# A change to a kernel

A Trainium2 kernel in raw Bass. Each change is traced through the code before it is run; then its result is given, and at the end why.

## The inputs

From the reference program:

~~~python
D_MODEL = 1024
BATCH = 1
SEQ = 512
DEPTH = 2
CTX_LEN = 256
GRID_W = 64
N_POOL_GROUPS = 4
POOL_GROUP = 128
POOL_WIDTH = N_POOL_GROUPS * POOL_GROUP
POOL_WINDOWS = (2, 4, 8, 16)
GLA_HEADS = 4
GLA_DK = 64
GLA_DV = 128
GLA_KW = GLA_HEADS * GLA_DK
GLA_VW = GLA_HEADS * GLA_DV
GATE_RANK = 16
GATE_TAU = 16.0
CHUNK = 64
D_FF = 2816
N_MOD = 9
EPS = 1e-6
OFF_K = 0
OFF_V = OFF_K + GLA_KW
OFF_AF = OFF_V + GLA_VW
OFF_AB = OFF_AF + GATE_RANK
OFF_Q = OFF_AB + GATE_RANK
OFF_R = OFF_Q + GLA_KW
OFF_POOL = OFF_R + GLA_VW
OFF_GP = OFF_POOL + POOL_WIDTH
OFF_GG = OFF_GP + D_MODEL
IN_COLS = OFF_GG + D_MODEL
kernel_name = "hybrid_pool_gla_macaron_dit"
_drawn_inputs = setup_inputs
def setup_inputs(seed: int = 0) -> dict:
    key = jax.random.key(seed)
    ks = jax.random.split(key, 24)
    f32 = jnp.float32
    L = DEPTH
    def nrm(k, shape, fan):
        return jax.random.normal(k, shape, f32) * (fan ** -0.5)
    def near_one(k, shape):
        return 1.0 + 0.02 * jax.random.normal(k, shape, f32)
    def small(k, shape, s):
        return s * jax.random.normal(k, shape, f32)
    return {
        "x": jax.random.normal(ks[0], (BATCH, SEQ, D_MODEL), f32),
        "c": jax.random.normal(ks[1], (BATCH, D_MODEL), f32),
        "ctx": jax.random.normal(ks[2], (BATCH, CTX_LEN, D_MODEL), f32),
        "c_ctx": jax.random.normal(ks[3], (D_MODEL,), f32),
        "w_mod": nrm(ks[4], (L, D_MODEL, N_MOD * D_MODEL), D_MODEL),
        "b_mod": small(ks[5], (L, N_MOD * D_MODEL), 0.02),
        "norm_w": near_one(ks[6], (L, 3, D_MODEL)),
        "ffn1_up": nrm(ks[7], (L, D_MODEL, 2 * D_FF), D_MODEL),
        "ffn1_down": nrm(ks[8], (L, D_FF, D_MODEL), D_FF),
        "w_in": nrm(ks[9], (L, D_MODEL, IN_COLS), D_MODEL),
        "w_af_up": nrm(ks[10], (L, GATE_RANK, GLA_KW), GATE_RANK),
        "b_af": small(ks[11], (L, GLA_KW), 0.1),
        "w_ab_up": nrm(ks[12], (L, GATE_RANK, GLA_KW), GATE_RANK),
        "b_ab": small(ks[13], (L, GLA_KW), 0.1),
        "gla_norm_w": near_one(ks[14], (L, GLA_DV)),
        "pool_w": nrm(ks[15], (L, N_POOL_GROUPS, POOL_GROUP, POOL_GROUP), POOL_GROUP),
        "pool_scale": near_one(ks[16], (L, POOL_WIDTH)),
        "w_br_pool": nrm(ks[17], (L, POOL_WIDTH, D_MODEL), POOL_WIDTH),
        "w_br_gla": nrm(ks[18], (L, GLA_VW, D_MODEL), GLA_VW),
        "w_out": nrm(ks[19], (L, D_MODEL, D_MODEL), D_MODEL),
        "ffn2_up": nrm(ks[20], (L, D_MODEL, 2 * D_FF), D_MODEL),
        "ffn2_down": nrm(ks[21], (L, D_FF, D_MODEL), D_FF),
        "final_norm_w": near_one(ks[22], (D_MODEL,)),
    }
def setup_inputs(seed=0):
    import zlib
    import numpy as np
    out = dict(_drawn_inputs(seed))
    spreads = {}
    factors = {'b_af': 3.124, 'b_ab': 3.597, 'gla_norm_w': 8.0, 'pool_scale': 6.014, 'final_norm_w': 2.82}
    for name, (base, spread) in spreads.items():
        noise = np.random.default_rng([zlib.crc32(name.encode()), seed]).standard_normal(out[name].shape)
        drawn = base * np.exp(spread * noise) if base else spread * noise
        out[name] = __import__('jax').numpy.asarray(drawn.astype(out[name].dtype))
    for name, factor in factors.items():
        out[name] = (out[name] * factor).astype(out[name].dtype)
    return out
~~~

## The kernel

This version passes the check below. Parts that the changes do not touch are left out, as marked.

~~~python
from contextlib import ExitStack
import numpy as np
import concourse.bass as bass
from concourse import mybir
P = 128
D = 1024
SEQ = 512
CTX = 256
NT = SEQ + CTX
DEPTH = 2
GRID_W = 64
GRID_H = SEQ // GRID_W
WINDOWS = (2, 4, 8, 16)
HEADS = 4
DK = 64
DV = 128
KW = HEADS * DK
# ... lines 18 to 37 left out
MODC = N_MOD * DC
# ... lines 39 to 45 left out
JOB_COLS = 2 * 2 * P // BLK
# ... lines 47 to 103 left out
    two = lambda what, off, i: [(what, off + (2 * i + s) * P, P, 2 * i + s) for s in range(2)]
    return [two("k", OFF_K, 0), [("a", OFF_AF, 2 * RANK, 0)], two("q", OFF_Q, 0), two("v", OFF_V, 0), two("v", OFF_V, 1)]
def fill_units():
    two = lambda what, off: [(what, off + i * P, P, i) for i in range(4)]
# ... lines 108 to 120 left out
def gla_slot(l, kind, pr=0, i=0):
# ... lines 122 to 140 left out
def build(nc, t):
    plan = make_plan()
    ctx = ExitStack()
    def sem(name):
        return ctx.enter_context(nc.semaphore(name))
    def sb(name, shape, dt=F32):
        return ctx.enter_context(nc.sbuf_tensor(name, shape, dt))
# ... lines 148 to 155 left out
    masks = sb("masks", [P, 2, 2 * P], U8)
# ... lines 157 to 162 left out
    class Layout:
        def __init__(self):
            self.stack, self.n = ExitStack(), 0
        def __call__(self, name, shape, dt=F32):
            return self.stack.enter_context(nc.sbuf_tensor(name, shape, dt))
# ... lines 168 to 214 left out
    qbd = lay("qbd", [P, 2, 2, NT])
# ... lines 216 to 220 left out
    kt = lay("kt", [P, 2, NT])
    att = lay("att", [P, 2, 2 * P])
# ... lines 223 to 249 left out
    ps = ctx.enter_context(nc.psum_tensor("ps", [P, 8 * 512], F32))
    def bank(b, c0=0, n=512):
        return ps[:, 512 * b + c0:512 * b + c0 + n]
    def pair_ps(b, s, part, rows=P):
        t0, n = part
        c = 512 * (3 * b + s) if t0 == 0 else 512 * (3 * b + 2) + CTX * s
        return ps[0:rows, c:c + n]
# ... lines 257 to 314 left out
    prep_ready = sem("prep_ready")
# ... lines 316 to 321 left out
    att_ready = sem("att_ready")
# ... lines 323 to 357 left out
    def at_least(eng, s, value):
        if not isinstance(value, int) or value > 0:
            eng.wait_ge(s, value)
# ... lines 361 to 363 left out
    def first_mod_ps(j):
        b = FIRST_BANKS[(j - VEC_JOBS) // 2]
        return ps[0:2, 512 * b + 2 * P * (j % 2):512 * b + 2 * P * (j % 2 + 1)]
    class Steps:
        def __init__(self, eng, s):
            self.eng, self.s, self.n = eng, s, 0
        def link(self, ins):
            self.n += 1
            ins.then_inc(self.s, 1)
            self.eng.wait_ge(self.s, self.n)
# ... lines 374 to 387 left out
    def following(ph):
        nxt = plan[plan.index(ph) + 1]
        return nxt, {"proj": 1}.get(nxt["kind"], 2 * nxt["ffn"])
    def norm_parts(nxt):
        before = plan[plan.index(nxt) - 1] if nxt is not plan[0] else nxt
# ... lines 393 to 412 left out
    def fill_ps(j, part):
        return bank((3, 5)[j % 2]) if part[0] == 0 else bank(7 if j == FILL - 1 else (4, 2)[j % 2], 0, CTX)
# ... lines 415 to 423 left out
    def jobs_pending(ph):
        before = plan[plan.index(ph) - 1] if ph is not plan[0] else ph
        return before if before["jobs"] and ph is not plan[0] else None
    def batches_before(ph):
        return sum(1 for p in plan[:plan.index(ph)] if p["jobs"])
# ... lines 429 to 445 left out
                    job, g = UNIT_JOBS[unit - u0]
                    if job == "z":
                        z_products(pe, l, p0, g)
                    else:
                        transpose_v(pe, l, p0, g)
                unit += 1
    def z_products(pe, l, p0, g):
        pr, d = g // 2, g % 2
        at_least(pe, misc_free, MISC * l + g)
        pe.wait_ge(pair_free, p0 + 2)
        pe.wait_ge(s_mix, 16 * 4 * (l + 1))
        for t0, c in BOTH:
            mm = nc.tensor.matmul(ps[:, 3072 + t0:3072 + t0 + c], wup[0:2 * RANK, d, pr * P:(pr + 1) * P],
                                  alow[0:2 * RANK, t0:t0 + c], start=True, stop=True)
        mm.then_inc(misc_ready, 1)
    def transpose_v(pe, l, p0, g):
        pe.wait_ge(misc_free, MISC * l + 4 + g)
        pe.wait_ge(pair_free, p0 + 4 + g // 2)
        for b in range(NBLK):
            mm = nc.tensor.transpose(bank(6, b * P, P), vf[:, g % 2, b * P:(b + 1) * P], ident[:])
        mm.then_inc(misc_ready, 1)
    def pool_ps(g):
        return 3 if g % 2 == 0 else 5
    def pool_products(pe, l, p0, g):
        if g == 0:
            pe.wait_ge(fill_free, (FILL - 1) * (l + 1))
        if g == 1:
            pe.wait_ge(pair_free, p0)
        pe.wait_ge(pooled, 4 * l + g + 1)
        pe.wait_ge(s_poolw, 16 * (l + 1))
        pe.wait_ge(misc_free, MISC * l + 8 + max(0, g - 1))
        for t0, c in parts_of("proj", l, "u"):
            mm = nc.tensor.matmul(ps[:, 512 * pool_ps(g) + t0:512 * pool_ps(g) + t0 + c], poolw[:, g, :],
                                  u[:, g, t0:t0 + c], start=True, stop=True)
        mm.then_inc(misc_ready, 1)
    def fill_tensor(pe, l, u0, p0, unit_products):
        gla = gla_tensor(pe, l, p0)
        due = next(gla)
        def between(slot):
            nonlocal due
            while due <= slot:
                due = next(gla, NEVER)
        for j, (what, _, _, _) in enumerate(fill_units()):
            unit = u0 + AHEAD + j
            if j < 2:
                pe.wait_ge(pair_free, p0 + 4 + j)
            else:
                pe.wait_ge(fill_free, (FILL - 1) * l + j - 1)
            outs = [(pt, fill_ps(j, pt)) for pt in parts_of("proj", l, what)]
            mm = unit_products(unit, unit % 2, DC, hhi, hlo, outs, None, lambda slot: between(SLOTS * j + slot))
            mm.then_inc(w_used, 1)
        between(NEVER - 1)
    def o_before(l, pr):
        return 2 * sum(blocks(i) for i in range(l)) + pr * blocks(l)
    def kend(pr):
        return bsum[:, 0:2, :] if pr else kend0
    def kend_bank(pr, i):
        return 1 if pr else (0, 1, 6, 7)[i]
    def gla_tensor(pe, l, p0):
        nb = blocks(l)
        def transpose_kend(pr, i):
            d, half = KEND_ORDER[i]
            pe.wait_ge(kend_ready, 4 * l + 2 * pr + d + 1)
            if pr:
                pe.wait_ge(kpad_ready, 8 * l + 4 * pr + i)
            for b in range(NBLK // 2):
                t0 = (3 * half + b) * P
                mm = nc.tensor.transpose(bank(kend_bank(pr, i), b * P, P), kend(pr)[:, d, t0:t0 + P], ident[:])
            mm.then_inc(kend_t, 1)
        def kv_products(pr, s):
            kv0 = (2 * l + pr) * KV_STEPS
            at_least(pe, kv_used, kv0 + s - 1)
            for d, order in enumerate((FWD, BWD)):
                c = order[s]
                for h in range(2):
                    r = slice(h * DK, (h + 1) * DK)
                    mm = nc.tensor.matmul(bank(s % 2, d * DV, DV)[r], kpad[:, d, c // 2, c % 2, r],
                                          vt[:, c // 2, (2 * pr + h) * DV:(2 * pr + h + 1) * DV], start=True, stop=True)
            mm.then_inc(kv_ready, 1)
        def scores(pr, b):
            ob = o_before(l, pr)
            at_least(pe, att_ready, ob + b - 1)
# ... lines 528 to 535 stand in the diff
            pe.wait_ge(att_ready, ob + b + 1)
            at_least(pe, o_used, ob + b)
            o = bank(0, 0, 2 * P)
            terms = [(o[:, h * P:(h + 1) * P], vt[:, b, (2 * pr + h) * DV:(2 * pr + h + 1) * DV],
                      att[:, b % 2, h * P:(h + 1) * P]) for h in range(2)]
            for half in range(2):
                c = 2 * b + half
                for d, order in enumerate((FWD, BWD)):
                    if c != order[0]:
                        terms.append((o.rearrange("p (h c) -> p h c", h=2)[:, :, half * CHUNK:(half + 1) * CHUNK],
                                      states[:, d, c, :],
                                      qbd[:, d, :, c * CHUNK:(c + 1) * CHUNK]))
            for n, (out, lhsT, rhs) in enumerate(terms):
                mm = nc.tensor.matmul(out, lhsT, rhs, start=(n == 0), stop=(n == len(terms) - 1),
                                      skip_group_check=True)
            mm.then_inc(o_ready, 1)
        def variances(h):
            pe.wait_ge(osq_ready, 4 * l + h + 1)
            for b in range(nb):
                mm = nc.tensor.matmul(bank(1, h * NBLK + b, 1), osq[:, h, b * P:(b + 1) * P], ones[:, 0:1],
                                      start=True, stop=True)
            if h == HEADS - 1:
                mm.then_inc(ovar_ready, 1)
        for i in range(4):
            yield gla_slot(l, "kend", 0, i)
            if i == 0:
                pe.wait_ge(pair_free, p0 + 5)
            if i == 2:
                pe.wait_ge(misc_free, MISC * l + 6)
            transpose_kend(0, i)
        for pr in range(2):
            for s in range(KV_STEPS):
                yield gla_slot(l, "kv", pr, s)
                if s == 0:
                    pe.wait_ge(kpad_ready, 8 * l + 4 * pr + 2)
                    pe.wait_ge(misc_free, MISC * l + 6 + 2 * pr)
                    pe.wait_ge(kpad_zero, l + 1)
                    at_least(pe, o_used, o_before(l, pr))
                if s == 2:
                    pe.wait_ge(kpad_ready, 8 * l + 4 * pr + 4)
                kv_products(pr, s)
                if pr == 0 and s in (2, 3):
                    transpose_v(pe, l, p0, s)
                if s in ((4, 5), (7, 9))[pr]:
                    if pr == 0 and s == 4:
                        pe.wait_ge(misc_free, MISC * l + 8)
                    scores(pr, ((4, 5), (7, 9))[pr].index(s))
            for b in range(nb):
                yield gla_slot(l, "o", pr, b)
                if b == 0:
                    pe.wait_ge(kv_used, (2 * l + pr + 1) * KV_STEPS)
                outputs(pr, b)
                if b + 2 < nb:
                    yield gla_slot(l, "o", pr, b + 0.5)
                    scores(pr, b + 2)
                for i in range(4):
                    if pr == 0 and b <= 1 + i / 2 < b + 1:
                        yield gla_slot(l, "kend", 1, i)
                        transpose_kend(1, i)
                if pr == 1 and b in (2, 3):
                    yield gla_slot(l, "var", 1, b - 2)
                    variances(b - 2)
        for h in (2, 3):
            yield gla_slot(l, "var", 1, h)
            variances(h)
    def onorm_ps(h, buf):
        c = 3072 if h in (0, 3) else 1536 * (1 - buf) + NT * (h - 1)
        return ps[:, c:c + NT]
    def onorm_tensor(pe, l, buf, heads):
        pe.wait_ge(orec_ready, l + 1)
        for h in heads:
            if h == 3:
                pe.wait_ge(oy_ready, 4 * l + 1)
            for b in range(blocks(l)):
                mm = nc.tensor.transpose(onorm_ps(h, buf)[:, b * P:(b + 1) * P],
                                         tok[:, h * NBLK + b:h * NBLK + b + 1].to_broadcast([P, P]), ident[:])
            mm.then_inc(obc_ready, 1)
    def gates_steps(pe, l, p0, buf, unit, slot):
        if unit == 0 and slot in (1, 4, 7, 10):
            pool_products(pe, l, p0, (1, 4, 7, 10).index(slot))
        if unit == 1 and slot == 1:
            pe.wait_ge(misc_free, MISC * (l + 1))
            onorm_tensor(pe, l, buf, (0, 1, 2))
        if unit == 1 and slot == 9:
            onorm_tensor(pe, l, buf, (3,))
    def w_load_count(unit, slot4):
        return 4 * unit + (16 - 4 * slot4)
    def proj_scalar(act, steps, l, u0, p0, split_hi):
        unit = 0
        for n, units in enumerate(proj_pairs()):
            buf = (p0 + n) % 2
            for s, (what, _, _, _) in enumerate(units):
                if unit:
                    split_hi(u0 + unit + 1, (u0 + unit + 1) % 4, (u0 + unit + 1) % 2)
                if what in "ka" and s == len(units) - 1:
                    act.wait_ge(w_used, u0 + unit + 1)
                    act.wait_ge(pair_free, p0 + n)
                    for i, (_, _, m, idx) in enumerate(units):
                        for pt in parts_of("proj", l, what):
                            t0, c = pt
                            dst = alow[0:m, t0:t0 + c] if what == "a" else kq[:, idx, t0:t0 + c]
                            ins = nc.scalar.activation(dst, pair_ps(buf, i, pt, m), ACT.Copy)
                    ins.then_inc(pair_free, 1)
                job, g = UNIT_JOBS.get(unit, ("", 0))
                if job == "z":
                    row = (ROW_BAF, ROW_BAB)[g % 2] + g // 2
                    act.wait_ge(misc_ready, MISC * l + g + 1)
                    at_least(act, b_ready, 4 * l + g)
                    nc.scalar.activation(z[:, 0, :], ps[:, 3072:3072 + NT], ACT.Abs,
                                         bias=vecs[:, l, row:row + 1]).then_inc(z_abs, 1)
                    act.wait_ge(z_abs, 4 * l + g + 1)
                    if g == 0:
                        nc.scalar.preload_act_table_set("natural_log_exp_and_others")
                    steps.link(nc.scalar.activation(z[:, 0, :], z[:, 0, :], ACT.Exp, scale=-1.0))
                    nc.scalar.activation(z[:, 0, :], z[:, 0, :], ACT.Ln, bias=1.0).then_inc(z_log, 1)
                unit += 1
    def gla_scalar(act, steps, l, u0, p0, split_hi):
        nb = blocks(l)
        c = nb * P
        fill, done = fill_units(), 0
        def fill_to(slot):
            nonlocal done
            while done < FILL and SLOTS * (done + 1) + 1 <= slot:
                j = done
                unit = u0 + AHEAD + j + 2
                split_hi(unit, unit % 4, unit % 2)
                what, _, _, idx = fill[j]
# ... lines 663 to 678 left out
        def key_factors(pr):
            for d in range(2):
                nc.scalar.activation(kt[:, d, :], bsum[:, 2 * pr + d, :], ACT.Exp, scale=-1.0 / TAU).then_inc(ekt_ready, 1)
        def query_factors(pr):
            for d in range(2):
                for h in range(2):
                    r = slice(h * DK, (h + 1) * DK)
                    ins = nc.scalar.activation(qbd[r, d, h, 0:c], bsum[r, 2 * pr + d, 0:c], ACT.Exp, scale=1.0 / TAU)
                ins.then_inc(eq_ready, 1)
        def pad_kend(pr, i):
            d, half = KEND_ORDER[i]
            act.wait_ge(kend_t, 8 * l + 4 * pr + i + 1)
            src = bank(kend_bank(pr, i), 0, NT // 2).rearrange("p (b n) -> p b n", b=NBLK // 2)
            blk = slice(3 * half, 3 * half + 3)
# ... lines 693 to 708 left out
        for pr in range(2):
            ob = o_before(l, pr)
            for b in range(nb):
# ... lines 712 to 716 left out
                act.wait_ge(o_ready, ob + b + 1)
                nc.scalar.activation(kq[:, pr:pr + 3:2, b * P:(b + 1) * P],
                                     bank(0, 0, 2 * P).rearrange("p (h n) -> p h n", h=2), ACT.Copy).then_inc(o_used, 1)
# ... lines 720 to 722 left out
                if pr == 1 and b == 0:
                    act.wait_ge(o_used, ob)
# ... lines 725 to 734 left out
        src = bank(1, 0, HEADS * NBLK).rearrange("p (h b) -> p h b", h=HEADS)[:, :, 0:nb]
# ... lines 736 to 738 left out
    def gates_ahead_scalar(act, l, split_branch):
        c = blocks(l) * P
        for g in range(4):
            act.wait_ge(misc_ready, MISC * l + 9 + g)
            nc.scalar.activation(yphi[:, g * NT:g * NT + c], ps[:, 512 * pool_ps(g):512 * pool_ps(g) + c], ACT.Copy,
# ... lines 744 to 751 left out
    def proj_vector(dve, steps, l, u0, p0, split_lo):
        nc.vector.memset(wup[:], 0.0).then_inc(set_up, 1)
        unit = 0
        for n, units in enumerate(proj_pairs()):
            buf = (p0 + n) % 2
            for s, (what, _, _, idx) in enumerate(units):
# ... lines 758 to 762 left out
                if what in "qv" and s == len(units) - 1:
                    dve.wait_ge(w_used, u0 + unit + 1)
                    dve.wait_ge(pair_free, p0 + n)
                    if what == "v":
                        at_least(dve, misc_ready, MISC * l + 3 + idx)
                    for i, (_, _, m, k) in enumerate(units):
                        for pt in parts_of("proj", l, what):
                            t0, c = pt
                            dst = kq[:, 2 + k, t0:t0 + c] if what == "q" else vf[:, i, t0:t0 + c]
                            ins = nc.vector.tensor_scalar(dst, pair_ps(buf, i, pt), DK ** -0.5 if what == "q" else 1.0,
                                                          None, ALU.mult)
                    ins.then_inc(pair_free, 1)
                job, g = UNIT_JOBS.get(unit, ("", 0))
                if job == "z":
                    d = g % 2
                    row = (ROW_BAF, ROW_BAB)[d] + g // 2
                    dve.wait_ge(z_abs, 4 * l + g + 1)
                    nc.vector.tensor_scalar(z[:, 1, :], ps[:, 3072:3072 + NT], vecs[:, l, row:row + 1], 0.0,
                                            ALU.add, ALU.min).then_inc(misc_free, 1)
                    dve.wait_ge(z_log, 4 * l + g + 1)
                    dve.wait_ge(misc_free, MISC * l + g + 1)
                    steps.link(nc.vector.tensor_tensor(z[:, 1, :], z[:, 1, :], z[:, 0, :], ALU.subtract))
                    if g == 0:
                        dve.wait_ge(s_mix, 16 * 4 * (l + 1))
                    if d == 0:
                        nc.vector.tensor_tensor_scan(bsum[:, g, :], reset[:], z[:, 1, :], 0.0, ALU.mult,
                                                     ALU.add).then_inc(b_ready, 1)
                    else:
                        steps.link(nc.vector.tensor_tensor_scan(z[:, 2, :], reset[:], z[:, 1, :], 0.0, ALU.mult, ALU.add))
                        zc = z[:, 2, :].rearrange("p (n c) -> p n c", c=CHUNK)
                        steps.link(nc.vector.tensor_tensor(
                            z[:, 0, :].rearrange("p (n c) -> p n c", c=CHUNK),
                            zc[:, :, CHUNK - 1:CHUNK].to_broadcast([P, NCH, CHUNK]), zc, ALU.subtract))
                        nc.vector.tensor_tensor(bsum[:, g, :], z[:, 0, :], z[:, 1, :], ALU.add).then_inc(b_ready, 1)
                elif job == "vt":
                    if g == 0:
                        to_end(dve, l, 0)
                    else:
                        scale_kend(dve, l, 0)
                    copy_v(dve, l, g)
                unit += 1
    def copy_v(dve, l, g):
        dve.wait_ge(misc_ready, MISC * l + 5 + g)
        nc.vector.tensor_copy(vt[:, :, g * DV:(g + 1) * DV],
                              bank(6, 0, NT).rearrange("p (b n) -> p b n", b=NBLK)).then_inc(misc_free, 1)
    def to_end(dve, l, pr):
        dve.wait_ge(b_ready, 4 * l + 2 * pr + 2)
        if pr:
            dve.wait_ge(eq_ready, 4 * l + 2)
        for d in range(2):
            b = bsum[:, 2 * pr + d, :].rearrange("p (n c) -> p n c", c=CHUNK)
            e = (CHUNK - 1, 0)[d]
            nc.vector.tensor_tensor(kend(pr)[:, d, :].rearrange("p (n c) -> p n c", c=CHUNK),
                                    b[:, :, e:e + 1].to_broadcast([P, NCH, CHUNK]), b, ALU.subtract).then_inc(d_ready, 1)
    def scale_kend(dve, l, pr):
        for d in range(2):
            dve.wait_ge(eend_ready, 4 * l + 2 * pr + d + 1)
            nc.vector.tensor_tensor(kend(pr)[:, d, :], kq[:, pr, :], kend(pr)[:, d, :], ALU.mult).then_inc(kend_ready, 1)
    def scale_queries(dve, l, pr, d, h):
        c = blocks(l) * P
        dve.wait_ge(eq_ready, 4 * l + 2 * pr + d + 1)
        r = slice(h * DK, (h + 1) * DK)
        ins = nc.vector.tensor_tensor(qbd[r, d, h, 0:c], kq[r, 2 + pr, 0:c], qbd[r, d, h, 0:c], ALU.mult)
        if h:
            ins.then_inc(prep_ready, 1)
    def gla_vector(dve, steps, l, u0, split_lo):
        nb = blocks(l)
        done = 0
        def fill_to(slot):
            nonlocal done
            while done < FILL and SLOTS * (done + 1) + 1 <= slot:
                unit = u0 + AHEAD + done + 2
                split_lo(unit, unit % 4, unit % 2)
                done += 1
        def scale_keys(pr, d):
            dve.wait_ge(ekt_ready, 4 * l + 2 * pr + d + 1)
            nc.vector.tensor_tensor(kt[:, d, :], kq[:, pr, :], kt[:, d, :], ALU.mult)
        def mask_scores(pr, b):
            ob = o_before(l, pr)
            dve.wait_ge(s_ready, ob + b + 1)
            at_least(dve, o_ready, ob + b - 1)
            steps.link(nc.vector.copy_predicated(att[:, b % 2, :], masks[:, 0, :], bank(6 + b % 2, 0, 2 * P)))
            nc.vector.copy_predicated(att[:, b % 2, :], masks[:, 1, :],
                                      bank(6 + b % 2, 2 * P, 2 * P)).then_inc(att_ready, 1)
        def state_step(pr, s):
            kv0 = (2 * l + pr) * KV_STEPS
            dve.wait_ge(kv_ready, kv0 + s + 1)
            if s:
                dve.wait_ge(kv_used, kv0 + s)
            for d, order in enumerate((FWD, BWD)):
                ch, nxt = order[s], order[s + 1]
                kv = bank(s % 2, d * DV, DV)
                if s == 0:
                    ins = nc.vector.tensor_copy(states[:, d, nxt, :], kv)
                else:
                    ins = nc.vector.scalar_tensor_tensor(
                        out=states[:, d, nxt, :], in0=states[:, d, ch, :], scalar=dec[:, d, ch:ch + 1],
                        in1=kv, op0=ALU.mult, op1=ALU.add)
            ins.then_inc(kv_used, 1)
        unit = u0 + AHEAD + 1
        split_lo(unit, unit % 4, unit % 2)
        scale_keys(0, 0)
        scale_queries(dve, l, 0, 1, 0)
        scale_queries(dve, l, 0, 1, 1)
        dve.wait_ge(dec_ready, 2 * l + 1)
        for s in range(KV_STEPS):
            fill_to(gla_slot(l, "kv", 0, s))
            state_step(0, s)
            if s == 1:
                scale_keys(0, 1)
            if s in (2, 3):
                copy_v(dve, l, s)
            if s in (5, 6):
                mask_scores(0, s - 5)
        to_end(dve, l, 1)
        for b in range(2, nb):
            fill_to(gla_slot(l, "o", 0, b - 1.5))
            mask_scores(0, b)
            if b == 2:
                scale_kend(dve, l, 1)
        fill_to(gla_slot(l, "o", 0, nb - 1))
        dve.wait_ge(o_ready, o_before(l, 0) + nb)
        dve.wait_ge(dec_ready, 2 * l + 2)
        for s in range(KV_STEPS):
            fill_to(gla_slot(l, "kv", 1, s))
            state_step(1, s)
            if s in (1, 2):
                scale_keys(1, s - 1)
            if 3 <= s <= 6:
                scale_queries(dve, l, 1, (s - 3) // 2, (s - 3) % 2)
            if s == 8:
                mask_scores(1, 0)
        mask_scores(1, 1)
        for b in range(2, nb):
            fill_to(gla_slot(l, "o", 1, b - 1.5))
            mask_scores(1, b)
        fill_to(gla_slot(l, "var", 1, HEADS - 1))
        dve.wait_ge(ostd_ready, l + 1)
        v = tok[:].rearrange("p (h b) -> p h b", h=HEADS)[:, :, 0:nb]
        nc.vector.reciprocal(v, v).then_inc(orec_ready, 1)
        fill_to(NEVER)
    def gates_ahead_vector(dve, l, buf, split_branch):
        c = blocks(l) * P
        for g in range(4):
            dve.wait_ge(yp_hi, 4 * l + g + 1)
            nc.vector.scalar_tensor_tensor(
                out=yplo[:, g * NT:g * NT + c], in0=ps[:, 512 * pool_ps(g):512 * pool_ps(g) + c],
                scalar=vecs[:, l, ROW_PS + g:ROW_PS + g + 1], in1=yphi[:, g * NT:g * NT + c].bitcast(F32),
                op0=ALU.mult, op1=ALU.subtract).then_inc(misc_free, 1)
        split_branch()
        for h in range(HEADS):
            dve.wait_ge(obc_ready, 4 * l + (1, 3, 3, 4)[h])
            dve.wait_ge(oscaled, 4 * l + h + 1)
            nc.vector.scalar_tensor_tensor(
                out=kq[:, h // 2 + 2 * (h % 2), 0:c], in0=onorm_ps(h, buf)[:, 0:c], scalar=vecs[:, l, ROW_GN:ROW_GN + 1],
                in1=bsum[:, h, 0:c], op0=ALU.mult, op1=ALU.mult).then_inc(oy_ready, 1)
            if h:
                split_output(dve, l, h - 1, c)
        split_output(dve, l, HEADS - 1, c)
    def split_output(dve, l, h, c):
        dve.wait_ge(yghi_ready, 4 * l + h + 1)
        nc.vector.tensor_tensor(yglo[:, h * NT:h * NT + c], kq[:, h // 2 + 2 * (h % 2), 0:c],
                                yghi[:, h * NT:h * NT + c].bitcast(F32), ALU.subtract).then_inc(yg_ready, 1)
    with ctx:
        block = ctx.enter_context(nc.Block())
        @block.sync
        def _(sp):
            wm = [t["w_mod"][l].rearrange("(c p) n -> p c n", p=P) for l in range(DEPTH)]
            def load_mod(job, layer, buf, unit):
                at_least(sp, w_used, unit)
                if isinstance(job, int) and job < START_JOBS + 2:
                    sp.wait_ge(mod_done, START_JOBS)
                else:
                    sp.wait_ge(mod_step, DC * 2 * (job - START_JOBS - 1))
                sp.dma_start(modraw[:, buf], wm[layer][:, :, ds((job - layer * MODJ) * 2 * P, 2 * P)]
                             ).then_inc(mod_loaded[buf], 16)
            def load_unit(unit, slot, src, k, cols=P):
                at_least(sp, lo_split, unit - 3)
                sp.dma_start(wraw[:, slot, 0:k, 0:cols], src).then_inc(w_loaded[slot], 16)
            for l in range(DEPTH):
                for name, row in (("b_mod", ROW_BMOD), ("norm_w", ROW_NORM), ("b_af", ROW_BAF),
                                  ("b_ab", ROW_BAB), ("gla_norm_w", ROW_GN), ("pool_scale", ROW_PS)):
                    src = t[name][l]
                    src = src.rearrange("a (r q) -> (a r) q", q=P) if len(src.shape) == 2 else \
                        src.rearrange("(r q) -> r q", q=P)
                    sp.dma_start(vrow[row:row + src.shape[0], l, :], src).then_inc(s_rows, 16)
            sp.dma_start(vrow[ROW_X1:ROW_X1 + DC, 0, :], t["c"][0].rearrange("(r q) -> r q", q=P)).then_inc(s_rows, 16)
            sp.dma_start(vrow[ROW_X2:ROW_X2 + DC, 0, :], t["c_ctx"].rearrange("(r q) -> r q", q=P)).then_inc(s_rows, 16)
            sp.dma_start(vrow[ROW_X1:ROW_X1 + DC, 1, :], t["final_norm_w"].rearrange("(r q) -> r q", q=P)).then_inc(s_rows, 16)
            for j in FIRST_ORDER:
                sp.dma_start(first_mod_columns(j), wm[0][:, :, j * 2 * P:(j + 1) * 2 * P]).then_inc(first_loaded[j], 16)
            for ph in plan:
                l, kind, u0, j0 = ph["layer"], ph["kind"], ph["unit"], ph["job"]
                f0, fk = THIRDS[ph["third"]]
# ... lines 957 to 1012 left out
        def _(pe):
# ... lines 1014 to 1059 left out
            def norm_sum(parts, used, squares):
                blocks_in = [b for pt in parts for b in part_blocks(pt)]
                pe.wait_ge(sq_used, used)
                for j in range(SQ_ADDED - 1, DC):
                    if j >= SQ_ADDED:
                        pe.wait_ge(sq_ready, squares - DC + j + 1)
                    for b in blocks_in:
                        src = (ssq if j < SQ_ADDED else sq[:, j % 2])[:, b * P:(b + 1) * P]
                        mm = nc.tensor.matmul(bank(7, 256 + b, 1), src, ones[:, 0:1],
# ... lines 1069 to 1073 left out
            def norm_spread(n, parts, jobs):
                pe.wait_ge(mod_done, jobs)
                pe.wait_ge(rec_ready, n + 1)
                for pt in parts:
                    for b in part_blocks(pt):
                        mm = nc.tensor.transpose(bank(6, b * P, P), tok[:, b:b + 1].to_broadcast([P, P]), ident[:])
                mm.then_inc(bc_ready, 1)
            def mod_sums(ph):
                n0, n1 = jobs_of(ph)
                pe.wait_ge(mod_reduced, n1 - START_JOBS)
                at = plan.index(ph) % 2, n0 - ph["job"], n1 - ph["job"]
                for q in range(P // BLK):
                    mm = nc.tensor.matmul(bank(6, 0, 4 * (n1 - n0))[BLK * q:BLK * (q + 1)], fold[:],
                                          mred[:, at[0], at[1]:at[2], q:JOB_COLS:P // BLK], start=True, stop=True)
# ... lines 1088 to 1090 left out
            for l in range(DEPTH):
                mm = nc.tensor.transpose(bank(7, l * P, ROWS[l]), vrow[0:ROWS[l], l, :], ident[0:ROWS[l], 0:ROWS[l]])
# ... lines 1093 to 1095 left out
            for j in range(DC):
                at_least(pe, xt_used, j - 1)
                for b in range(NBLK):
                    mm = nc.tensor.transpose(bank(2 * (j % 2), b * P, P), xrow[:, b, j * P:(j + 1) * P], ident[:])
# ... lines 1100 to 1111 left out
            def transpose_first_mod(i):
                pe.wait_ge(first_row, i + 1)
                for b in range(4 * i, 4 * i + 4):
                    mm = nc.tensor.transpose(bank(5, 2 * b, 2), mod_row[0:2, b * P:(b + 1) * P], ident[0:2, 0:2])
                mm.then_inc(first_t, 1)
            def first_sums(i):
                pe.wait_ge(first_step, 2 * DC * (i + 1))
                for j in (2 * i, 2 * i + 1):
                    for c in range(2):
                        for h in range(2):
                            mm = nc.tensor.matmul(bank(5, P + 4 * j + 2 * c + h, 1), first_acc[:, j, c, h * P:(h + 1) * P],
# ... lines 1123 to 1129 left out
            for b in range(NBLK):
                mm = nc.tensor.transpose(bank(6, b * P, P), tok[:, b:b + 1].to_broadcast([P, P]), ident[:])
# ... lines 1132 to 1150 left out
            def products_ahead(ph, s, part, kk):
# ... lines 1152 to 1154 left out
                o = bank(3 * (p % 2) + s % 2, 0, n)
                first = part is ph["ahead"][0]
                if first:
                    at_least(pe, pair_free, p - 1)
# ... lines 1159 to 1180 left out
            for n_ph, ph in enumerate(plan):
# ... lines 1182 to 1190 left out
                for a, b, jobs in segments(ph):
                    def body(i, jobs=jobs):
                        for h in range(2):
                            pair, buf = p0 + 2 * i + h, (p0 + h) % 2
                            at_least(pe, pair_free, pair - 1)
# ... lines 1196 to 1236 left out
            for j in range(DC):
                pe.wait_ge(ht_ready, h_base(3 * DEPTH) + j + 1)
                at_least(pe, out_row, j - 1)
                for b in range(XBLK):
                    mm = nc.tensor.transpose(bank(j % 2, b * P, P), htmp[:, j % 2, b * P:(b + 1) * P], ident[:])
                mm.then_inc(out_t, 1)
        @block.scalar
        def _(act):
            steps = Steps(act, act_step)
            def split_hi(unit, slot4, slot2, used=None):
                act.wait_ge(w_loaded[slot4], w_load_count(unit, slot4))
                at_least(act, w_used, unit - 1 if used is None else used)
# ... lines 1249 to 1269 left out
            def tail(ph):
# ... lines 1271 to 1276 left out
                nxt = plan[plan.index(ph) + 1]
# ... lines 1278 to 1292 left out
            def squares(n, j, parts):
                at_least(act, sq_used, SQ_ADDED * n + j - 1)
# ... lines 1295 to 1297 left out
            def root(n, parts):
                act.wait_ge(var_ready, n + 1)
                b, nb = parts[0][0] // P, sum(pt[1] for pt in parts) // P
                nc.scalar.activation(tok[:, b:b + nb], bank(7, 256 + b, nb), ACT.Sqrt, bias=eps[:, 0:1],
# ... lines 1302 to 1325 left out
            for j in range(DC):
                act.wait_ge(xt_ready, j + 1)
                nc.scalar.activation(x[:, j * NT:(j + 1) * NT], bank(2 * (j % 2), 0, NT), ACT.Copy).then_inc(xt_used, 1)
# ... lines 1329 to 1336 left out
            for n_ph, ph in enumerate(plan):
# ... lines 1338 to 1340 left out
                if kind == "proj":
                    proj_scalar(act, steps, l, u0, p0, split_hi)
                    gla_scalar(act, steps, l, u0, p0, split_hi)
# ... lines 1344 to 1391 left out
            for j in range(DC):
                act.wait_ge(out_t, j + 1)
                nc.scalar.activation(orow[:, :, j * P:(j + 1) * P], bank(j % 2).rearrange("p (b n) -> p b n", b=XBLK),
                                     ACT.Copy).then_inc(out_row, 1)
        @block.vector
        def _(dve):
            steps = Steps(dve, dve_step)
# ... lines 1399 to 1402 left out
            def mod_accumulate(job, buf, ks):
                if ks[0] == 0:
                    dve.wait_ge(mod_loaded[buf], 8 * job + (16 - 8 * buf - 8 * START_JOBS))
                for k in ks:
                    for c in range(2):
# ... lines 1408 to 1410 left out
                        else:
                            dve.wait_ge(mod_step, 2 * DC * (job - START_JOBS) + 2 * k - 1 + c)
                            ins = nc.vector.scalar_tensor_tensor(
# ... lines 1414 to 1417 left out
            def mod_reduce(ph, job, buf, i, h):
# ... lines 1419 to 1421 left out
                at = JOB_COLS * (8 * (plan.index(ph) % 2) + h)
                nc.vector.tensor_reduce(mred[:].rearrange("p a j n -> p (a j n)")[:, ds(2 * JOB_COLS * i + at, JOB_COLS)],
                                        htmp[:, 0, 0:4 * P].rearrange("p (j n) -> p j n", n=BLK),
                                        mybir.AxisListType.X, ALU.add).then_inc(mod_reduced, 1)
            def mod_finish(ph):
# ... lines 1427 to 1429 left out
                sums = bank(6, 0, 4 * (n1 - n0)).rearrange("p (j c h) -> p j c h", c=2, h=2)
                row = ROW_BMOD + 2 * (n0 - layer * MODJ)
                for c in range(2):
                    at = c * DEPTH * MODC + 2 * n0
                    ins = nc.vector.tensor_tensor(
                        modv[:, at:at + 2 * (n1 - n0)].rearrange("p (j h) -> p j h", h=2), sums[:, :, c, :],
# ... lines 1436 to 1441 left out
            def first_accumulate(i):
# ... lines 1443 to 1445 left out
                for k in range(DC):
                    if i == 1 and k == DC // 2:
                        reciprocals(0, BOTH)
                    for c in range(2):
# ... lines 1450 to 1453 left out
                        else:
                            dve.wait_ge(first_step, 2 * DC * i + 2 * k - 1 + c)
                            ins = nc.vector.scalar_tensor_tensor(out=acc, in0=columns[:, :, k, :], scalar=scalar, in1=acc,
                                                                 op0=ALU.mult, op1=ALU.add)
                        ins.then_inc(first_step, 1)
            def first_modulation():
                first_accumulate(0)
                first_accumulate(1)
                for i in range(2):
                    dve.wait_ge(mod_sum, 4 * i + 4)
                    nc.vector.tensor_copy(mod_row[0:2, 4 * i * P:4 * (i + 1) * P],
                                          ps[0:2, 512 * FIRST_BANKS[i]:512 * (FIRST_BANKS[i] + 1)]
# ... lines 1466 to 1471 left out
                for e in range(2):
                    at = e * DEPTH * MODC
                    nc.vector.tensor_tensor(
                        modv[:, at:at + n].rearrange("p (j h) -> p j h", h=2),
                        bank(5, P, 2 * n).rearrange("p (j c h) -> p j c h", c=2, h=2)[:, :, e, :],
                        vecs[:, 0, ROW_BMOD:ROW_BMOD + n].rearrange("p (j h) -> p j h", h=2), ALU.add)
                    ins = nc.vector.tensor_tensor(
                        modv[:, at + n:at + 2 * START_JOBS],
                        bank(5, 0, 2 * n).rearrange("p (n c) -> p n c", c=2)[:, :, e],
                        vecs[:, 0, ROW_BMOD + n:ROW_BMOD + 2 * START_JOBS], ALU.add)
                ins.then_inc(mod_done, START_JOBS)
            def amplitudes(l, which):
                dve.wait_ge(mod_done, mod_needed(l, 3 * which + 2))
                for e in range(2):
                    sc = e * DEPTH * MODC + l * MODC + (3 * which + 1) * DC
                    steps.link(nc.vector.scalar_tensor_tensor(
# ... lines 1488 to 1514 left out
            def norm_chunk(ph, i):
                nxt, which = following(ph)
                norm_step(i, 3 * nxt["layer"] + which, nxt["layer"], which, norm_parts(nxt), h_row,
                          ps[:, 3072:3072 + NT])
# ... lines 1519 to 1524 left out
            def update_ahead(ph, s, half):
# ... lines 1526 to 1532 left out
                nc.vector.scalar_tensor_tensor(
                    out=x[:, n * NT + t0:n * NT + t0 + m], in0=bank(3 * (p % 2) + s % 2, 0, m),
# ... lines 1535 to 1569 left out
            steps.link(nc.vector.tensor_tensor(fold[:], ident[:, 0:BLK], ident[:, BLK:2 * BLK], ALU.add))
            for q in (2, 3):
                steps.link(nc.vector.tensor_tensor(fold[:], fold[:], ident[:, BLK * q:BLK * (q + 1)], ALU.add))
            dve.wait_ge(vec_t, 1)
            for l in range(DEPTH):
                ins = nc.vector.tensor_copy(vecs[:, l, 0:ROWS[l]], bank(7, l * P, ROWS[l]))
# ... lines 1576 to 1578 left out
            nc.vector.tensor_copy(masks[:].rearrange("p d n -> p (d n)"), mrow[:])
# ... lines 1580 to 1583 left out
            for i in range(2 * DC + 1):
                norm_step(i, 0, 0, 0, BOTH, h_row, ps[:, 3072:3072 + NT])
            for n_ph, ph in enumerate(plan):
# ... lines 1587 to 1589 left out
                if kind == "proj":
                    proj_vector(dve, steps, l, u0, p0, split_lo)
                    gla_vector(dve, steps, l, u0, split_lo)
                    continue
                def make_gates(kind=kind, l=l, ph=ph):
                    w = {"out": 5}.get(kind, 2 + 6 * ph["ffn"])
                    dve.wait_ge(mod_done, mod_needed(l, w + 1))
                    for e in range(2):
                        g0 = e * DEPTH * MODC + l * MODC + w * DC
                        steps.link(nc.vector.tensor_scalar(gate[:, e * DC:(e + 1) * DC], modv[:, g0:g0 + DC],
# ... lines 1600 to 1605 left out
                for a, b, jobs in segments(ph):
                    def body(i, jobs=jobs):
                        for h in range(2):
# ... lines 1609 to 1626 left out
                            if kind == "up":
                                dve.wait_ge(silu_done, s0 + 2 * i + h + 1)
                                at_least(dve, m_ready, m0 + 2 * i + h - 1)
                                for pt in parts:
                                    ins = nc.vector.tensor_tensor(mtmp[:, h, pt[0]:pt[0] + pt[1]], pair_ps(buf, 1, pt),
# ... lines 1632 to 1637 left out
                            elif kind in ("down", "out"):
                                dve.wait_ge(w_used, unit + 2)
                                for s in range(2):
                                    n = 4 * i + 2 * h + s
                                    for t0, m in parts:
                                        e = cond_of((t0, m))
                                        ins = nc.vector.scalar_tensor_tensor(
# ... lines 1645 to 1650 left out
                            else:
                                dve.wait_ge(w_used, unit + 2)
                                dve.wait_ge(pair_free, pair)
                                for s in range(2):
                                    for t0, m in parts:
                                        v = mf[:, s, ds(i * NT + t0, m)]
                                        ins = nc.vector.tensor_tensor(v, pair_ps(buf, s, (t0, m)), v, ALU.mult)
# ... lines 1658 to 1670 left out
            for j in range(DC):
                at_least(dve, out_t, j - 1)
                nc.vector.scalar_tensor_tensor(out=htmp[:, j % 2, 0:SEQ], in0=x[:, j * NT:j * NT + SEQ],
                                               scalar=vecs[:, 1, ROW_X1 + j:ROW_X1 + j + 1], in1=ps[:, 3072:3072 + SEQ],
                                               op0=ALU.mult, op1=ALU.mult).then_inc(ht_ready, 1)
        @block.gpsimd
        def _(pool):
            steps = Steps(pool, pool_step)
            def add_squares(j, parts, squares, used):
                t0, c = parts[0][0], sum(pt[1] for pt in parts)
                pool.wait_ge(sq_ready, squares)
                at_least(pool, sq_used, used - 1)
                nc.gpsimd.tensor_tensor(ssq[:, t0:t0 + c], ssq[:, t0:t0 + c], sq[:, j % 2, t0:t0 + c],
                                        ALU.add).then_inc(sq_used, 1)
            def odd_chunks(a, parts):
                for i in range(1, 2 * DC, 2):
                    e, j = divmod(i, DC)
                    t0, m = parts[e]
                    col = slice(j * NT + t0, j * NT + t0 + m)
# ... lines 1690 to 1693 left out
            def windows(n, w, rows):
# ... lines 1695 to 1697 left out
                while k < w:
                    m = n + w - 2 * k
                    steps.link(nc.gpsimd.tensor_tensor(view(1 - i, 0, m), view(i, 0, m), view(i, k, k + m), ALU.add))
                    i, k = 1 - i, 2 * k
                return view(i, 0, n), view(1 - i, 0, n)
            def pad_edges(n, w, rows):
                v = padded[0][:, 0:rows * (n + w)].rearrange("p (r c) -> p r c", c=n + w)
                steps.link(nc.gpsimd.memset(v[:, :, 0:w // 2], 0.0))
                steps.link(nc.gpsimd.memset(v[:, :, n + w // 2:n + w], 0.0))
                return v[:, :, w // 2:n + w // 2]
            def pool_groups(l, p0):
                pool.wait_ge(s_mix, 16 * 4 * (l + 1))
                pool.wait_ge(misc_ready, MISC * l + 8)
                for g, w in enumerate(WINDOWS):
                    pool.wait_ge(fill_free, (FILL - 1) * l + g + 1)
                    src = u[:, g, :]
                    if w // 2 >= GRID_H:
                        rows, n = 1, SEQ // 2
                        steps.link(nc.gpsimd.tensor_tensor(racc[:, 0:n], src[:, 0:n], src[:, n:2 * n], ALU.add))
                        while n > GRID_W:
                            n //= 2
                            steps.link(nc.gpsimd.tensor_tensor(racc[:, 0:n], racc[:, 0:n], racc[:, n:2 * n], ALU.add))
                    else:
                        rows = GRID_H
                        steps.link(nc.gpsimd.tensor_copy(racc[:, 0:GRID_W], src[:, 0:GRID_W]))
                        steps.link(nc.gpsimd.tensor_tensor(racc[:, GRID_W:], src[:, GRID_W:SEQ],
                                                           src[:, 0:SEQ - GRID_W], ALU.add))
                        for o in range(-(w // 2), w // 2):
                            if o not in (-1, 0):
                                a, b = max(0, -o) * GRID_W, (GRID_H - max(0, o)) * GRID_W
                                steps.link(nc.gpsimd.tensor_tensor(racc[:, a:b], racc[:, a:b],
                                                                   src[:, a + o * GRID_W:b + o * GRID_W], ALU.add))
                    inner = pad_edges(GRID_W, w, rows)
                    steps.link(nc.gpsimd.tensor_tensor(
# ... lines 1732 to 1734 left out
                    steps.link(nc.gpsimd.tensor_tensor(
# ... lines 1736 to 1739 left out
                    ins = nc.gpsimd.tensor_tensor(tokens, free, tokens, ALU.subtract)
                    if l < DEPTH - 1:
                        steps.link(ins)
                        inner = pad_edges(CTX, w, 1)
                        steps.link(nc.gpsimd.tensor_copy(inner, src[:, None, SEQ:NT]))
                        sums, free = windows(CTX, w, 1)
                        half = GRID_W // 2
                        for a, b, rec in ((0, half, recs[:, g, None, GRID_H:GRID_H + half]),
# ... lines 1748 to 1750 left out
                            steps.link(nc.gpsimd.tensor_tensor(free[:, :, a:b], sums[:, :, a:b], rec, ALU.mult))
                        ins = nc.gpsimd.tensor_tensor(src[:, None, SEQ:NT], free, src[:, None, SEQ:NT], ALU.subtract)
                    ins.then_inc(pooled, 1)
                    pool.wait_ge(pooled, 4 * l + g + 1)
            def clear_squares(n):
                at_least(pool, var_ready, n)
                steps.link(nc.gpsimd.memset(ssq[:], 0.0))
# ... lines 1758 to 1761 left out
            for ph in plan:
                l, kind, u0, p0 = ph["layer"], ph["kind"], ph["unit"], ph["pair"]
                if kind == "proj":
                    if l == 0:
                        steps.link(nc.gpsimd.memset(att[:], 0.0))
                    pool.wait_ge(misc_ready, MISC * l + 4)
                    pool.wait_ge(b_ready, 4 * (l + 1))
                    steps.link(nc.gpsimd.memset(qbd[DK:P, :, 0, :], 0.0))
                    nc.gpsimd.memset(qbd[0:DK, :, 1, :], 0.0).then_inc(qbd_zero, 1)
                    pool.wait_ge(qbd_zero, l + 1)
                    steps.link(nc.gpsimd.memset(kpad[CHUNK:P, :, :, 0, :], 0.0))
# ... lines 1773 to 1802 left out
    same = source // CHUNK == target // CHUNK
# ... lines 1804 to 1829 left out
~~~

## The check

Each version is built for the chip and then run in the instruction-level simulator with its race detector on. The run must end, and the outputs must be finite and agree with the reference within bounds. A version can fail by a data race, a semaphore race, a deadlock, NaN or inf, wrong values, a read of memory that it has not written, or a refusal by the build. The simulator fills memory that was never written with NaN and refuses most reads of bytes that still belong to an earlier tile.

## Change 1, to the kernel above

~~~diff
--- before.py
+++ after.py
@@ -528,8 +528,10 @@
             if b == 0:
                 pe.wait_ge(prep_ready, 4 * l + 2 * pr + 2)
             for d in range(2):
-                mm = nc.tensor.matmul(bank(6 + b % 2, d * 2 * P, 2 * P), kt[:, d, b * P:(b + 1) * P],
-                                      qbd[:, d, :, b * P:(b + 1) * P], start=True, stop=True)
+                for h in range(2):
+                    r = slice(h * DK, (h + 1) * DK)
+                    mm = nc.tensor.matmul(bank(6 + b % 2, (2 * d + h) * P, P), kt[r, d, b * P:(b + 1) * P],
+                                          qbd[r, d, h, b * P:(b + 1) * P], start=True, stop=True)
             mm.then_inc(s_ready, 1)
         def outputs(pr, b):
             ob = o_before(l, pr)
~~~

### Trace

1. The diff has one hunk, in `scores(pr, b)`. Per `d`, one matmul with 128 contraction rows and 256 columns becomes two, `h` = 0 and 1. Each has 64 contraction rows `r` and 128 columns, and goes to `bank(6 + b % 2, (2 * d + h) * P, P)`. It touches `kt`, `qbd`, PSUM banks 6 and 7, and `s_ready`, which keeps one increment per call.

2. Is the output layout unchanged? Before, `d`=0 covered columns 0..255, with head 0 at 0..127 and head 1 at 128..255, because the moving view was [h, token]. `d`=1 covered 256..511. Now (d,h) = (0,0), (0,1), (1,0), (1,1) start at 0, 128, 256, 384. These are the same places, and the end at 512 is the bank's end. `mask_scores` reads 0..255 and 256..511, so its input layout is intact.

3. Are the values the same? `query_factors` and `scale_queries` fill `qbd[r, d, h, ...]` only on the head's own 64 rows, and Pool clears the others with `qbd[DK:P, :, 0, :]` and `qbd[0:DK, :, 1, :]`. The old sum over 128 rows added 64 zero products for each head. The new sum drops exactly those, so the arithmetic agrees.

4. Are the operands ready? The wait at `b` = 0 is `prep_ready >= 4 * l + 2 * pr + 2`, and it precedes both new matmuls. `scale_queries` increments at `h` = 1, after `h` = 0 on the same Vector queue. The bytes read are a subset of those read before, under the same wait. No new producer is needed.

5. Does `start=True` four times in one bank destroy anything? For b=0, bank 6 has its bits cleared before columns 0, 128, 256 and 384 are written. Only bits are cleared, not data, and no later product accumulates onto the earlier columns. Each product is a single group with `stop=True`. This closes as sound.

6. Are shapes and placement legal? For h=0, lhsT is [64,128] from partition 0 and rhs is [64,128] from the same partition. For h=1 both start at partition 64. Outputs cover partitions 0..127 and 512 bytes inside one bank. Both start partitions are permitted row positions, so no refusal follows.

7. Which part of the array does each matmul occupy? h=0 uses rows 0..63, and h=1 uses rows 64..127. For b=0 the stream is low, high, low, high, all to bank 6 and all four partition quadrants. For b=1 it is the same into bank 7. A middle block b=3 uses bank 7, and the last block b=5 (where `nb` is 6) uses bank 7 again.

8. Can low and high run at once? The Trainium skill's TensorE page states that matmuls in distinct row groups run concurrently, with starts about 4 ns apart. A 128-column stream lasts tens of nanoseconds, so h=0 is still writing when h=1 starts. In-order completion does not stop this overlap. No `wait_ge` stands between the four matmuls, and only the last carries `s_ready`.

9. Does the overlap matter when columns are disjoint, 0..127 against 128..255? The Trainium skill's PSUM page says different row tiles may not access one bank at the same time, and that software has to synchronise them. It reports `PSUM_COLLISION` for two row tiles in one bank and quadrant at four or more fp32 columns. Here there are 128 columns and the quadrants are identical. Disjoint columns give no protection.

10. Was this hazard present before? The old matmul spanned all 128 rows, so both `d` products used one full row tile. The `kv_products` pair splits outputs by `[r]`, partitions 0..63 and 64..127, with full contraction. Those are column tiles, which may share a bank on disjoint partitions. That case differs from row tiles writing the same partitions.

11. Do other accesses add a fault? `s_ready` sits on the last matmul, and matmuls complete in program order, so `mask_scores` waits for all four. Reuse of the bank is held by `at_least(pe, att_ready, ob + b - 1)`, as before: b=2 waits for block 0 to be masked. Semaphore totals are unchanged, so no deadlock arises.

12. Values, layout, readiness, bits and counts hold. The remaining fault recurs in each call: unordered writes from row tiles 0..63 and 64..127 to one bank and the same quadrants. A detector that treats the tensor queue as wholly ordered would let the version through, since the numbers are right. The forecast is a PSUM bank conflict at the first `scores(0, 0)`, between (d,h) = (0,0) and (0,1) in bank 6.

Verdict before the run: it fails with a data race (chance of passing: 27 in 100).

### Result

The version failed with a data race.

~~~text
PsumBankConflict: PSUM bank conflict (core 0): PE WRITE(ps) and the earlier PE WRITE(ps) both use PSUM bank 6, partitions 0-31, and nothing orders them: the earlier instruction is PE instruction #3903 and engine PE is only synchronized with PE instructions through #3890. PSUM collision: two Tensor Engine matmuls from different row tiles (stationary operands at SBUF partitions 0 and 64, tiling mode 64x128) write the same PSUM bank quadrant (partitions 0-127 and 0-127) without ordering. The PE array runs different row tiles of one tiling mode concurrently; on trn2 this is NRT error 1004 (PSUM_COLLISION) at 4 or more fp32 columns per matmul and silently wrong sums at 1-2 columns.
Prior Instruction I-5277 :  PE Matmult wait:S[prep_ready]>=2 out=[dt.float32@ps_set+3072:[[4096, 128], [1, 128]]] in=[dt.float32@qbd_set:[[3072, 64], [1, 128]], dt.float32@kt_set:[[1536, 64], [1, 128]]] start_tensor_calc=True stop_tensor_calc=True tile_size=(64, 128) tile_position=(0, 0) 
Current Instruction I-5278 :  PE Matmult out=[dt.float32@ps_set+3200:[[4096, 128], [1, 128]]] in=[dt.float32@qbd_set+197376:[[3072, 64], [1, 128]], dt.float32@kt_set+98304:[[1536, 64], [1, 128]]] start_tensor_calc=True stop_tensor_calc=True tile_size=(64, 128) tile_position=(64, 0) 
~~~

## Trying a fix

Steps 8 and 9 found this: I-5277 reads partitions 0 to 63 and I-5278 partitions 64 to 127, both write bank 6, and nothing orders them. A completed wait between the two row tiles is needed. Grouping by `h` needs one such wait per block.

~~~diff
--- before.py
+++ after.py
@@ -321,4 +321,5 @@
     s_ready = sem("s_ready")
     att_ready = sem("att_ready")
+    low_ready = sem("low_ready")
     o_ready = sem("o_ready")
     o_used = sem("o_used")
@@ -528,9 +529,12 @@
             if b == 0:
                 pe.wait_ge(prep_ready, 4 * l + 2 * pr + 2)
-            for d in range(2):
-                for h in range(2):
-                    r = slice(h * DK, (h + 1) * DK)
+            for h in range(2):
+                r = slice(h * DK, (h + 1) * DK)
+                for d in range(2):
                     mm = nc.tensor.matmul(bank(6 + b % 2, (2 * d + h) * P, P), kt[r, d, b * P:(b + 1) * P],
                                           qbd[r, d, h, b * P:(b + 1) * P], start=True, stop=True)
+                if h == 0:
+                    mm.then_inc(low_ready, 1)
+                    pe.wait_ge(low_ready, ob + b + 1)
             mm.then_inc(s_ready, 1)
         def outputs(pr, b):
~~~

The wait orders both `h` = 0 products before either `h` = 1 product. Calls of `scores` follow `ob + b`, so the count rises by one per call and is met by work already issued. Bank reuse stays behind `att_ready`, and `s_ready` still comes last. The new risks are one more semaphore against the limit and any left-out use that relied on the old operands; both look small. Chance of passing: 91 in 100.

The patched version passed the check.

The run confirms that one completed wait between the row tiles clears the reported conflict in every block, and that no count or later fault stops the version; it was not run on a chip. The patch cures the fault and keeps the 64-row products. It gives up overlap between the two row tiles, since `pe.wait_ge(low_ready, ob + b + 1)` holds the Tensor queue.

## Why change 1 failed

The rule stands in the Trainium skill's PSUM page: TensorE writes from different row tiles of one tiling mode must not meet in one bank and quadrant, and software has to order them. Before the change, each matmul of `scores` contracted over all 128 partitions, so there was one row tile and queue order was enough. At 128 columns a chip raises error 1004, so it would be harmed too.

The trace in hindsight. Steps 7 to 9 decided it, and they hold. The pair that step 12 forecast is the one reported, and its doubt, a detector that "treats the tensor queue as wholly ordered", is settled: the checker objects. Step 7's `nb` of 6 and step 4's other `prep_ready` increments rest on left-out lines; neither carries the verdict. Step 4 also did not follow `scale_keys(0, 1)`. Its write is covered because `scores(0, 0)` comes after `kv_products(0, 4)`, which in layer 0 waits for `kv_used` 3, reached after that write on the Vector queue.

To carry over. When a matmul's contraction is split by partition slices, list each part's starting SBUF partition and its output bank and quadrants. Parts from different row tiles of one tiling mode that write one bank and a common quadrant need a completed wait or an explicit drain between them, even when their columns are disjoint; otherwise their outputs have to go to different banks or quadrants.
